# A change to a kernel

A Trainium2 kernel in raw Bass. Each change is traced through the code before it is run; then its result is given, and at the end why.

## The inputs

From the reference program:

~~~python
D_MODEL = 1024
BATCH = 1
SEQ = 1024
DEPTH = 1
HEAD_DIM = 64
N_Q_HEADS = 8
N_KV_HEADS = 2
ATTN_WIDTH = N_Q_HEADS * HEAD_DIM
KV_WIDTH = N_KV_HEADS * HEAD_DIM
CONV_WIDTH = D_MODEL - ATTN_WIDTH
MIX_WIDTH = ATTN_WIDTH + CONV_WIDTH
CONV_KERNEL = 31
WINDOW = 128
BLOCK = 128
ROPE_THETA = 10000.0
EPS = 1e-6
IN_WIDTH = ATTN_WIDTH + 2 * KV_WIDTH + ATTN_WIDTH + 2 * CONV_WIDTH + CONV_WIDTH
kernel_name = "hybrid_swa_sink_conformer_adaln"
_drawn_inputs = setup_inputs
def setup_inputs(seed: int = 0) -> dict:
    key = jax.random.key(seed)
    ks = jax.random.split(key, 16)
    f32 = jnp.float32
    n = lambda k, shape, s: jax.random.normal(k, shape, f32) * s
    return {
        "x": n(ks[0], (BATCH, SEQ, D_MODEL), 1.0),
        "c": n(ks[1], (BATCH, D_MODEL), 1.0),
        "w_ada": n(ks[2], (DEPTH, D_MODEL, 3 * D_MODEL), 0.5 * D_MODEL ** -0.5),
        "b_ada": n(ks[3], (DEPTH, 3 * D_MODEL), 0.02),
        "norm_w": 1.0 + n(ks[4], (DEPTH, D_MODEL), 0.02),
        "w_in": n(ks[5], (DEPTH, D_MODEL, IN_WIDTH), D_MODEL ** -0.5),
        "q_norm_w": 1.0 + n(ks[6], (DEPTH, HEAD_DIM), 0.02),
        "k_norm_w": 1.0 + n(ks[7], (DEPTH, HEAD_DIM), 0.02),
        "sinks": n(ks[8], (DEPTH, N_Q_HEADS), 0.5),
        "conv_w": n(ks[9], (DEPTH, CONV_KERNEL, CONV_WIDTH), CONV_KERNEL ** -0.5),
        "conv_b": n(ks[10], (DEPTH, CONV_WIDTH), 0.02),
        "ln_w": 1.0 + n(ks[11], (DEPTH, CONV_WIDTH), 0.02),
        "ln_b": n(ks[12], (DEPTH, CONV_WIDTH), 0.02),
        "w_out": n(ks[13], (DEPTH, MIX_WIDTH, D_MODEL), MIX_WIDTH ** -0.5),
    }
def setup_inputs(seed=0):
    import zlib
    import numpy as np
    out = dict(_drawn_inputs(seed))
    spreads = {}
    factors = {'b_ada': 7.04,
     'norm_w': 8.0,
     'q_norm_w': 8.0,
     'k_norm_w': 8.0,
     'sinks': 64.0,
     'conv_b': 26.486,
     'ln_w': 39.335,
     'ln_b': 40.595}
    for name, (base, spread) in spreads.items():
        noise = np.random.default_rng([zlib.crc32(name.encode()), seed]).standard_normal(out[name].shape)
        drawn = base * np.exp(spread * noise) if base else spread * noise
        out[name] = __import__('jax').numpy.asarray(drawn.astype(out[name].dtype))
    for name, factor in factors.items():
        out[name] = (out[name] * factor).astype(out[name].dtype)
    return out
~~~

## The kernel

This version passes the check below. Parts that the changes do not touch are left out, as marked.

~~~python
from contextlib import ExitStack
import numpy as np
import concourse.bass as bass
from concourse import mybir
F32 = mybir.dt.float32
F32R = mybir.dt.float32r
U8 = mybir.dt.uint8
ALU = mybir.AluOpType
ACT = mybir.ActivationFunctionType
AX = mybir.AxisListType
P = 128
D = 1024
S = 1024
HALF = 512
KT = D // P
NT = S // P
DH = 64
# ... lines 18 to 20 left out
TAPS = 31
PAD = TAPS - 1
ZW = S + 32
NCT = 4
EPS = 1e-6
FILL = -1.0e38
U = 256
Q0, K0, GA0, A0, G0, GB0 = 0, 512, 768, 1280, 1792, 2304
def build(nc, x, c, w_ada, b_ada, norm_w, w_in, q_norm_w, k_norm_w, sinks,
          conv_w, conv_b, ln_w, ln_b, w_out, rope_rows, out):
    base = 16512
    def at(name, shape, dtype, offset):
        return nc.alloc_sbuf_tensor_at(name, [P] + shape, dtype, offset=base + offset)
    H_AT, W_AT, RAW_AT, XG_AT, C_AT, S_AT = 0, 65536, 131072, 143360, 176128, 201216
    Z_AT = W_AT
    h = at("h", [2, KT, S], F32R, H_AT)
    wts = at("wts", [4, 2, KT, U], F32R, W_AT)
    sel0 = at("sel0", [NH, P], F32, Z_AT)
    pcur = [at("pcur0", [GRP, P], F32, Z_AT + 4096), at("pcur1", [GRP, P], F32, XG_AT + 24576)]
    pprev = [at("pprev0", [GRP, P], F32, Z_AT + 6144), at("pprev1", [GRP, P], F32, XG_AT + 26624)]
# ... lines 41 to 46 stand in the diff
    junk = at("junk", [D], F32, Z_AT + 6656)
    ada_acc = at("ada_acc", [2, 2, 2 * P], F32, Z_AT + 10752)
    gdiag = at("gdiag", [NT, P], F32, Z_AT + 8192)
    raw = at("raw", [3, 1024], F32, RAW_AT)
    xs = at("xs", [NT, D], F32, XG_AT)
    att = at("att", [NCT, S], F32, XG_AT)
    gb = at("gb", [NCT, S], F32, XG_AT + 16384)
    gacc = at("gacc", [D], F32, XG_AT + 16384)
    sel1 = at("sel1", [NH, P], F32, XG_AT + 16384 + 12288)
    xr = at("xr", [NT, D], F32, XG_AT)
    z = at("z", [NCT, ZW], F32, C_AT)
    cacc = at("cacc", [2, S], F32, C_AT + 4 * 4 * ZW)
    slab = at("slab", [3, KT, 2, P], F32, C_AT)
    lnbuf = at("lnbuf", [2, ZW], F32, C_AT + 2 * 4 * ZW)
    v = at("v", [5, P], F32, S_AT)
    qT = at("qT", [GRP, P], F32, S_AT + 2560)
    kT = at("kT", [2, P], F32, S_AT + 4608)
    ropr = at("ropr", [P], F32, S_AT + 5632)
    tab = at("tab", [2, 2, NKV, DH], F32, S_AT + 6144)
    gbc = at("gbc", [D], F32, S_AT)
    obuf = at("obuf", [2, HALF], F32, S_AT + 4096)
# ... lines 68 to 73 left out
    ident = small("ident", [P])
    ones = small("ones", [P])
# ... lines 76 to 81 left out
    mhalf = small("mhalf", [10])
    cact = small("cact", [KT])
    tiny = small("tiny", [12])
    ssx = small("ssx", [NT])
    rsx = small("rsx", [NT])
# ... lines 87 to 97 left out
    lnc = small("lnc", [4, NCT])
    assert spot[0] <= 229344 - base, spot[0]
    C_C, C_NW, C_SH, C_SC, C_GT, C_CB, C_LW, C_LB = 0, 8, 16, 24, 32, 40, 44, 48
    with ExitStack() as ctx:
        def psum(name, shape):
            return ctx.enter_context(nc.psum_tensor(name, [P] + shape, F32))
        def sem(name):
            return ctx.enter_context(nc.semaphore(name))
        pm = psum("pm", [3, HALF])
        ps = psum("ps", [2, HALF])
        tr = psum("tr", [2, HALF])
        pv = psum("pv", [HALF])
        s_vec, s_cw, s_bc = sem("s_vec"), sem("s_cw"), sem("s_bc")
        s_x = [sem(f"s_x{t}") for t in range(NT)]
        s_slab = [sem(f"s_slab{i}") for i in range(3)]
        s_raw = [sem(f"s_raw{i}") for i in range(3)]
        s_rope = sem("s_rope")
        s_xr = [sem(f"s_xr{t}") for t in range(NT)]
        s_out = sem("s_out")
        g_const, g_rsx, g_lo, g_tab = sem("g_const"), sem("g_rsx"), sem("g_lo"), sem("g_tab")
        g_rs, g_mask, g_rope = sem("g_rs"), sem("g_mask"), sem("g_rope")
        g_blk0, g_ylo, g_fin, g_link = sem("g_blk0"), sem("g_ylo"), sem("g_fin"), sem("g_link")
# ... lines 120 to 126 stand in the diff
        a_link = sem("a_link")
        d_cact, d_xn, d_ada, d_ab, d_hhi, d_hlo = sem("d_cact"), sem("d_xn"), sem("d_ada"), sem("d_ab"), sem("d_hhi"), sem("d_hlo")
        d_glu, d_conv, d_gp, d_gcol, d_ss, d_qn = sem("d_glu"), sem("d_conv"), sem("d_gp"), sem("d_gcol"), sem("d_ss"), sem("d_qn")
        d_cp, d_nmx, d_rden, d_gate, d_ya = sem("d_cp"), sem("d_nmx"), sem("d_rden"), sem("d_gate"), sem("d_ya")
        d_gdiag, d_s23, d_dm, d_var, d_ldiag, d_e, d_v, d_yb, d_o, d_link = (
            sem("d_gdiag"), sem("d_s23"), sem("d_dm"), sem("d_var"), sem("d_ldiag"), sem("d_e"), sem("d_v"),
            sem("d_yb"), sem("d_o"), sem("d_link"))
# ... lines 134 to 143 stand in the diff
        def transfers(u, p):
            src, c0 = units[u]
            if src is w_in:
                return 4 if GA0 <= c0 < A0 else 1
            return 2 if p == 0 else 1
        raw_due = []
        total = [0, 0, 0]
        for r, (kind, i) in enumerate(raws):
            total[r % 3] += 16 * (transfers(*pieces[i]) if kind == "w" else 1)
            raw_due.append(total[r % 3])
        def split_done(u, p=1):
            return pieces.index((u, p)) + 1
# ... lines 156 to 161 stand in the diff
            k0 = 0
            for vec, n in ((c, 8), (norm_w, 8), (b_ada, 24), (conv_b, 4), (ln_w, 4), (ln_b, 4)):
                sp.dma_start(vrows[k0:k0 + n, :], vec[0].rearrange("(r p) -> r p", p=P)).then_inc(s_vec, 16)
                k0 += n
            for t in range(4):
                sp.dma_start(xs[:, t, :], x[0, t * P:(t + 1) * P, :]).then_inc(s_x[t], 16)
            def load_raw(r):
                kind, i = raws[r]
                if r >= 3:
                    was, n = raws[r - 3]
                    sp.wait_ge(g_lo if was == "w" else d_gp, n + 1)
                dst = raw[:, r % 3, :]
                if kind == "g":
                    sp.dma_start(dst, w_ada[0, i * P:(i + 1) * P, 2 * D:3 * D]).then_inc(s_raw[r % 3], 16)
                    return
                u, p = pieces[i]
                src, c0 = units[u]
                if src is w_out and p == 0:
                    for g in range(NKV):
                        sp.dma_start(raw[g * DH:(g + 1) * DH, r % 3, :].rearrange("p (k n) -> p k n", k=4),
                                     src[0, g * 256:(g + 1) * 256, c0:c0 + U].rearrange("(k p) n -> p k n", p=DH)
# ... lines 183 to 195 left out
            def load_slab(k):
                if k >= 3:
                    sp.wait_ge(p_ada, k - 2)
# ... lines 199 to 205 left out
            sp.dma_start(cwrows[0:TAPS, :], conv_w[0]).then_inc(s_cw, 16)
# ... lines 207 to 210 left out
            sp.dma_start(wqk[:, 0, :], q_norm_w.to_broadcast([P, DH])).then_inc(s_bc, 16)
            sp.dma_start(wqk[:, 1, :], k_norm_w.to_broadcast([P, DH])).then_inc(s_bc, 16)
            sp.dma_start(snk[:, :], sinks.to_broadcast([P, NH])).then_inc(s_bc, 16)
            for k in range(3, KT):
                load_slab(k)
            for t in range(4, NT):
                sp.dma_start(xs[:, t, :], x[0, t * P:(t + 1) * P, :]).then_inc(s_x[t], 16)
            def load_rope(t):
                if t:
                    sp.wait_ge(g_tab, t)
                sp.dma_start(ropr[:, :], rope_rows[t * P:(t + 1) * P, :]).then_inc(s_rope, 16)
            r = 4
            while raws[r] != ("w", 12):
                load_raw(r)
                r += 1
            load_rope(0)
            load_raw(r)
            load_raw(r + 1)
            r += 2
            for t in range(1, NT):
                load_rope(t)
# ... lines 232 to 244 stand in the diff
                sp.dma_start(out[0, t * P:(t + 1) * P, n * HALF:(n + 1) * HALF],
                             xr[:, t, n * HALF:(n + 1) * HALF]).then_inc(s_out, 16)
            sp.wait_ge(s_out, 16 * 2 * NT)
        @block.gpsimd
        def _(gp):
            linked = [0]
            def link(ins):
                linked[0] += 1
                ins.then_inc(g_link, 1)
                gp.wait_ge(g_link, linked[0])
            gp.memset(ones[:, :], 1.0).then_inc(g_const, 1)
            gp.memset(mhalf[:, :], -0.5).then_inc(g_const, 1)
            gp.wait_ge(g_const, 2)
            gp.affine_select(out=ident[:, :], in_=ones[:, :], compare_op=ALU.is_equal, fill=0.0,
                             base=0, pattern=[[-1, P]], channel_multiplier=1).then_inc(g_const, 1)
            link(gp.affine_select(out=junk[:, 0:P], in_=ones[:, :], compare_op=ALU.is_gt, fill=0.0,
                                  base=0, pattern=[[1, P]], channel_multiplier=-1))
            gp.tensor_copy(later[:, :], junk[:, 0:P]).then_inc(g_const, 1)
            def rms_x(half):
                gp.wait_ge(a_ssx, 4 * half + 4)
                sl = slice(4 * half, 4 * half + 4)
                link(gp.tensor_scalar(tiny[:, 0:4], ssx[:, sl], 1.0 / D, EPS, ALU.mult, ALU.add))
                gp.tensor_tensor(rsx[:, sl], tiny[:, 0:4], mhalf[:, 0:4], ALU.pow).then_inc(g_rsx, 1)
            def w_lo(i):
                gp.wait_ge(a_hi, i + 1)
                slot, ks = whalf(i)
                gp.tensor_tensor(wts[:, slot, 1, ks, :],
                                 raw[:, raw_at["w", i] % 3, :].rearrange("p (k n) -> p k n", k=4),
                                 wts[:, slot, 0, ks, :].bitcast(F32), ALU.subtract).then_inc(g_lo, 1)
# ... lines 274 to 292 left out
            def rms_qk(t):
# ... lines 294 to 297 left out
                gp.tensor_tensor(rsq[:, :], tiny[:, 0:10], mhalf[:, :], ALU.pow).then_inc(g_rs, 1)
            def rope(t):
# ... lines 300 to 304 left out
                for i, part, grp, n in ((0, q, NKV, GRP), (1, k, 1, NKV)):
                    src = qk[:, part].rearrange("p (g j d) -> p g j d", g=grp, d=DH)
# ... lines 307 to 314 left out
                gp.tensor_tensor(rot1[:, :], rot1[:, :], rot2[:, :], ALU.add).then_inc(g_rope, 1)
# ... lines 316 to 327 left out
            for n in range(12):
# ... lines 329 to 335 left out
                if b2 == 0:
                    gp.wait_ge(a_sel, 2)
                    gp.affine_select(out=sel0[:, :, :], in_=sel0[:, :, :], compare_op=ALU.is_ge, fill=FILL,
                                     base=0, pattern=[[0, NH], [-1, P]], channel_multiplier=1).then_inc(g_blk0, 1)
                if n + 1 < NT:
                    tables(n + 1)
# ... lines 342 to 363 stand in the diff
                gp.wait_ge(s_xr[t], 16)
                sl = slice(n * HALF, (n + 1) * HALF)
                gp.tensor_tensor(xr[:, t, sl], xr[:, t, sl], obuf[:, i % 2, :], ALU.add).then_inc(g_fin, 1)
        @block.tensor
        def _(pe):
            pe.wait_ge(g_const, 4)
            pe.wait_ge(s_vec, 96)
            pe.transpose(pv[:, 0:52], vrows[0:52, :], ident[0:52, 0:52]).then_inc(p_rows, 1)
            def x_transposes(idx):
# ... lines 373 to 377 left out
                for t in range(4):
                    last = pe.transpose(tr[:, k % 2, t * P:(t + 1) * P], xs[:, 4 * half + t, k * P:(k + 1) * P], ident[:, :])
                last.then_inc(p_xT, 1)
            def ada_bank(k):
                return pv if k % 2 == 0 else ps[:, 1, :]
# ... lines 383 to 402 left out
            def channel_step(out, slot, col, half, k):
                sl = slice(half * HALF, (half + 1) * HALF)
# ... lines 405 to 415 left out
            for k in range(KT):
# ... lines 417 to 422 left out
                for bank, slot, col in early:
                    last = channel_step(bank, slot, col, 0, k)
                    if k == KT - 1:
                        last.then_inc(p_main, 1)
# ... lines 427 to 435 left out
            channel_tile(ps[:, 1, :], 1, 0, 1).then_inc(p_main, 1)
            channel_tile(pv[:, :], 0, 0, 1).then_inc(p_main, 1)
            pe.wait_ge(a_tanh, 1)
            channel_tile(pm[:, 0, :], 1, P, 1).then_inc(p_main, 1)
            pe.wait_ge(a_tanh, 2)
            channel_tile(pm[:, 1, :], 0, P, 1).then_inc(p_main, 1)
            def bank(i):
                return pm[:, (i - 6) % 3, :]
            def wait_bank(i):
# ... lines 445 to 451 left out
                elif j < 16:
                    pair, part = (j - 8) // 4, (j - 8) % 4
                    if part < 2:
                        pe.wait_ge(a_tanh, 4 + 2 * pair + part + 1)
                    else:
                        pe.wait_ge(d_glu, 4 + 2 * pair + part - 1)
# ... lines 458 to 462 left out
            for pair in range(2):
                for slot in (2, 0):
                    if pair == 0:
                        pe.wait_ge(g_lo, split_done(2 if slot == 2 else 3))
                    for half in range(2):
# ... lines 468 to 470 left out
                        last.then_inc(p_main, 1)
# ... lines 472 to 477 left out
            def transpose_qk(b):
# ... lines 479 to 487 left out
                pe.transpose(tr[:, 1, 0:P], rot1[:, 512:640], ident[:, :]).then_inc(p_T, 1)
            def scores(b, jj):
# ... lines 490 to 495 left out
                if 2 * (b - 1) + jj > 0:
                    pe.wait_ge(d_cp, 2 * (b - 1) + jj)
# ... lines 498 to 516 left out
            def times_v(b, g):
                pe.wait_ge(g_mask, 2 * b + g + 1)
                pe.wait_ge(a_v, b + 1)
                if b:
                    pe.wait_ge(a_att, b)
# ... lines 522 to 527 left out
                last.then_inc(p_PV, 1)
# ... lines 529 to 545 left out
            for t in range(NT):
                ts = slice(t * P, (t + 1) * P)
                for part in range(2):
                    i = 16 + 2 * t + part
                    for k in range(KT):
                        if t == 0 and part == 1 and k % 4 == 0:
                            pe.wait_ge(g_lo, split_done(6, k // 4))
                        attention_step(t, part * KT + k)
                        if k == 0:
                            wait_bank(i)
                        if part == 0:
                            o = bank(i).rearrange("p (s n) -> p s n", s=2)
                            w_hi, w_lo = wts[:, 2:4, 0, k, :], wts[:, 2:4, 1, k, :]
                        else:
                            o = bank(i)[:, 0:256]
                            w_hi, w_lo = wts[:, 1, 0, k, :], wts[:, 1, 1, k, :]
                        x_hi, x_lo = h[:, 0, k, ts], h[:, 1, k, ts]
                        pe.matmul(o, x_hi, w_hi, start=(k == 0), stop=False)
                        pe.matmul(o, x_hi, w_lo, start=False, stop=False)
                        last = pe.matmul(o, x_lo, w_hi, start=False, stop=(k == KT - 1))
                    last.then_inc(p_main, 1)
            def gate_row():
                pe.wait_ge(d_gdiag, 1)
                pe.wait_ge(a_pt, 2 * NT)
# ... lines 570 to 626 stand in the diff
                                         start=True, stop=True)
                    last.then_inc(p_bc, 1)
            for i in range(2 * NT):
                if i >= 5:
                    pe.wait_ge(d_o, i - 4)
# ... lines 632 to 639 stand in the diff
        def _(act):
            linked = [0]
            def link(ins):
                linked[0] += 1
                ins.then_inc(a_link, 1)
                act.wait_ge(a_link, linked[0])
            act.wait_ge(p_rows, 1)
            act.activation(cols[:, :], pv[:, 0:52], ACT.Copy).then_inc(a_cols, 1)
            act.wait_ge(a_cols, 1)
            act.activation(cact[:, :], cols[:, C_C:C_C + KT], ACT.Tanh, scale=0.5).then_inc(a_cols, 1)
            def sum_x(t):
# ... lines 651 to 653 left out
                act.activation(junk[:, :], xs[:, t, :], ACT.Square, accum_out=ssx[:, t:t + 1]).then_inc(a_ssx, 1)
            def w_hi(i):
# ... lines 656 to 658 left out
                if free[u]:
                    act.wait_ge(p_main, free[u])
                slot, ks = whalf(i)
                act.activation(wts[:, slot, 0, ks, :], raw[:, r % 3, :].rearrange("p (k n) -> p k n", k=4),
                               ACT.Copy).then_inc(a_hi, 1)
            def modulate(idx):
# ... lines 665 to 670 left out
                act.activation(h32[:, idx % 2, :], tr[:, idx % 2, :], ACT.Identity, scale=modA[:, k:k + 1],
                               bias=modB[:, k:k + 1]).then_inc(a_h32, 1)
# ... lines 673 to 678 left out
            act.activation(cw[:, :, :], pv[:, 64:192].rearrange("p (i t) -> p i t", t=32)[:, :, 0:TAPS], ACT.Copy,
                           scale=0.5).then_inc(a_cols, 1)
# ... lines 681 to 688 left out
            def tanh_g(i, half, src, use):
                act.wait_ge(p_main, use + 1)
                act.activation(z[:, i, PAD + half * HALF:PAD + (half + 1) * HALF], src, ACT.Tanh,
                               scale=0.5).then_inc(a_tanh, 1)
# ... lines 693 to 709 left out
            def squares_v(t):
                act.wait_ge(p_main, 16 + 2 * t + 2)
# ... lines 712 to 714 left out
                if t >= 5:
                    act.wait_ge(p_PV, 2 * (t - 4) + 2)
# ... lines 717 to 720 left out
                act.activation(v[:, t % 5, :], bank(17 + 2 * t)[:, P:2 * P], ACT.Copy, scale=0.5).then_inc(a_v, 1)
            def copy_pt(b, g):
                act.wait_ge(p_PT, 2 * b + g + 1)
                if b:
                    act.wait_ge(p_PV, 2 * b + g - 1)
                act.activation(pcur[g][:, :, :], tr[:, g, :].rearrange("p (j n) -> p j n", j=GRP), ACT.Copy).then_inc(a_pt, 1)
# ... lines 727 to 737 left out
            def copy_qk(b):
# ... lines 739 to 742 left out
                act.activation(kT[:, b % 2, :], tr[:, 1, 0:P], ACT.Copy).then_inc(a_qT, 1)
            def copy_scores(b, jj):
# ... lines 745 to 748 left out
                src = ps[:, :, :].rearrange("p g (j s n) -> p (g j) s n", j=2, s=2)[:, :, b % 2, :]
                act.activation(s[:, 4 * jj:4 * jj + 4, :], src, ACT.Copy).then_inc(a_sel, 1)
# ... lines 751 to 756 left out
            def copy_att(b):
                act.wait_ge(p_PV, 2 * b + 2)
                act.activation(att[:, :, b * P:(b + 1) * P], pv[:, :].rearrange("p (j n) -> p j n", j=GRP),
                               ACT.Copy).then_inc(a_att, 1)
            def tanh_gate(m, half):
                i = 32 + 2 * m + half
                act.wait_ge(p_main, i + 1)
                if m < NCT:
                    if m == 0:
                        act.wait_ge(d_gcol, 1)
                    if m == 2:
                        act.wait_ge(p_PV, 16)
# ... lines 769 to 771 left out
                else:
                    if m > NCT:
                        act.wait_ge(d_ya, 2 * (m - NCT - 1) + half + 1)
                    dst = obuf[:, half, :]
                act.activation(dst, bank(i), ACT.Tanh, scale=0.5).then_inc(a_tanh, 1)
            for n in range(16):
# ... lines 778 to 793 left out
                if 0 <= b4 < NT:
                    copy_att(b4)
                if n == 11:
                    tanh_gate(2, 0)
                    tanh_gate(2, 1)
                if 0 <= b3 < NT:
# ... lines 800 to 805 stand in the diff
                    w_hi(2 * n)
                    w_hi(2 * n + 1)
                if n == 12:
                    w_hi(22)
                    w_hi(23)
                if n == 13:
                    act.wait_ge(p_gbc, 1)
                    act.wait_ge(p_PV, 16)
# ... lines 814 to 844 stand in the diff
            def link(ins):
                linked[0] += 1
                ins.then_inc(d_link, 1)
                dve.wait_ge(d_link, linked[0])
            dve.wait_ge(a_cols, 2)
            link(dve.scalar_tensor_tensor(out=cact[:, :], in0=cact[:, :], scalar=1.0, in1=cols[:, C_C:C_C + KT],
                                          op0=ALU.add, op1=ALU.mult))
            dve.tensor_scalar(cact[:, :], cact[:, :], 0.5, None, ALU.mult).then_inc(d_cact, 1)
            dve.tensor_scalar(bs1[:, :], cols[:, C_SC:C_SC + KT], 1.0, None, ALU.add)
            for i, (c0, f) in enumerate(((C_LW, 0.5), (C_LB, 0.5), (C_LW, 0.25), (C_LB, 0.25))):
                last = dve.tensor_scalar(lnc[:, i, :], cols[:, c0:c0 + NCT], f, None, ALU.mult)
            last.then_inc(d_cact, 1)
            def normalize_x(t):
                dve.tensor_scalar(xs[:, t, :], xs[:, t, :], rsx[:, t:t + 1], None, ALU.mult).then_inc(d_xn, 1)
            def ada_sums(k):
# ... lines 860 to 864 left out
                for i in range(3):
                    for ch in range(2):
                        ct = 3 * ch + i
                        acc = ada_acc[:, k % 2, ch, :]
                        src = slab[:, k % 3, ct, :, :].rearrange("p a n -> p (a n)")
                        if i == 0:
                            ins = dve.tensor_scalar(acc, src, cact[:, ct:ct + 1], None, ALU.mult)
                        else:
                            dve.wait_ge(d_ada, 6 * k + 2 * i + ch - 1)
                            ins = dve.scalar_tensor_tensor(out=acc, in0=src, scalar=cact[:, ct:ct + 1], in1=acc,
                                                           op0=ALU.mult, op1=ALU.add)
                        ins.then_inc(d_ada, 1)
            def ada_finish(k):
                dve.wait_ge(p_ada, k + 1)
                b = pv if k % 2 == 0 else ps[:, 1, :]
                dve.scalar_tensor_tensor(out=modA[:, k:k + 1], in0=b[:, 1:2], scalar=bs1[:, k:k + 1],
                                         in1=cols[:, C_NW + k:C_NW + k + 1], op0=ALU.add, op1=ALU.mult).then_inc(d_ab, 1)
                dve.tensor_tensor(modB[:, k:k + 1], b[:, 0:1], cols[:, C_SH + k:C_SH + k + 1], ALU.add).then_inc(d_ab, 1)
            def split_h(idx):
                half, k = idx // KT, idx % KT
                sl = slice(half * HALF, (half + 1) * HALF)
                dve.wait_ge(a_h32, idx + 1)
                dve.tensor_copy(h[:, 0, k, sl], h32[:, idx % 2, :]).then_inc(d_hhi, 1)
                dve.wait_ge(d_hhi, idx + 1)
                dve.tensor_tensor(h[:, 1, k, sl], h32[:, idx % 2, :], h[:, 0, k, sl].bitcast(F32),
                                  ALU.subtract).then_inc(d_hlo, 1)
# ... lines 891 to 909 left out
            def glu(i, half, src, use, n_tanh):
                dve.wait_ge(p_main, use + 1)
                dve.wait_ge(a_tanh, n_tanh)
                sl = slice(PAD + half * HALF, PAD + (half + 1) * HALF)
                dve.scalar_tensor_tensor(out=z[:, i, sl], in0=z[:, i, sl], scalar=1.0, in1=src,
                                         op0=ALU.add, op1=ALU.mult).then_inc(d_glu, 1)
            done = [0]
            def conv(n):
                for s in range(done[0], done[0] + n):
                    g, j = s // TAPS, s % TAPS
                    if j == 0:
                        dve.wait_ge(d_link, linked[0])
                        dve.wait_ge(d_glu, 4 * g + 4)
                        if g == 1:
                            dve.wait_ge(d_conv, 2 * TAPS)
                    for e in range(2):
                        i = 2 * g + e
                        acc = cacc[:, e, :] if g == 0 else z[:, e, 0:S]
                        src = z[:, i, j:j + S]
                        if j == 0:
                            ins = dve.tensor_scalar(acc, src, cw[:, i, 0:1], cols[:, C_CB + i:C_CB + i + 1],
                                                    ALU.mult, ALU.add)
                        else:
                            dve.wait_ge(d_conv, 2 * s + e - 1)
                            ins = dve.scalar_tensor_tensor(out=acc, in0=src, scalar=cw[:, i, j:j + 1], in1=acc,
                                                           op0=ALU.mult, op1=ALU.add)
                        ins.then_inc(d_conv, 1)
                done[0] += n
# ... lines 938 to 940 left out
            glu(0, 1, pv[:, :], 5, 3)
            glu(1, 1, pm[:, 1, :], 7, 4)
            def gate_sum(i):
                r = raw_at["g", i]
                dve.wait_ge(s_raw[r % 3], raw_due[r])
                if i == 0:
                    dve.wait_ge(p_xT, 16)
                    ins = dve.tensor_scalar(gacc[:, :], raw[:, r % 3, :], cact[:, i:i + 1], None, ALU.mult)
                else:
                    dve.wait_ge(d_gp, i)
                    ins = dve.scalar_tensor_tensor(out=gacc[:, :], in0=raw[:, r % 3, :], scalar=cact[:, i:i + 1],
                                                   in1=gacc[:, :], op0=ALU.mult, op1=ALU.add)
                ins.then_inc(d_gp, 1)
            conv(2)
            for i in range(4):
                gate_sum(i)
                conv(1)
            glu(2, 0, pm[:, (10 - 6) % 3, :], 10, 5)
            conv(1)
            gate_sum(4)
            glu(2, 1, pm[:, (11 - 6) % 3, :], 11, 6)
# ... lines 962 to 968 stand in the diff
            dve.wait_ge(p_gcol, 1)
            dve.tensor_tensor(gcol[:, :], tr[:, 0, 0:KT], cols[:, C_GT:C_GT + KT], ALU.add).then_inc(d_gcol, 1)
            def bank(i):
                return pm[:, (i - 6) % 3, :]
            def sum_squares(t):
                dve.wait_ge(a_v, t + 1)
                if t:
                    dve.wait_ge(g_rs, t)
                dve.tensor_reduce(ssq[:, :], rot2[:, :].rearrange("p (h d) -> p h d", d=DH), AX.X, ALU.add).then_inc(d_ss, 1)
            def normalize_qk(t):
                dve.wait_ge(g_rs, t + 1)
                heads = qk[:, :].rearrange("p (h d) -> p h d", d=DH)
                dve.tensor_tensor(heads, heads, rsq[:, :].unsqueeze(2).to_broadcast([P, NH + NKV, DH]),
                                  ALU.mult).then_inc(d_qn, 1)
            def previous_keys(b, jj):
                s = sel1 if b % 2 else sel0
                dve.wait_ge(a_sel, 2 * b + jj + 1)
                src = ps[:, :, :].rearrange("p g (j s n) -> p (g j) s n", j=2, s=2)[:, :, 1 - b % 2, :]
                dve.copy_predicated(s[:, 4 * jj:4 * jj + 4, :], later[:, :].unsqueeze(1).to_broadcast([P, 4, P]),
                                    src).then_inc(d_cp, 1)
            def row_max(b):
# ... lines 990 to 992 left out
                else:
                    dve.wait_ge(d_cp, 2 * b)
                if b:
                    dve.wait_ge(a_exp, b)
                link(dve.tensor_reduce(nmx[:, b % 2, :], s[:, :, :], AX.X, ALU.max, negate=True))
                m = nmx[:, b % 2, :].rearrange("p (jj g jh) -> p jj g jh", jj=2, g=NKV)
                link(dve.tensor_tensor(m, m, nsnk[:, :].rearrange("p (g jj jh) -> p jj g jh", g=NKV, jj=2), ALU.min))
                dve.tensor_tensor(sdiff[:, :].rearrange("p (jj g jh) -> p jj g jh", jj=2, g=NKV), m,
                                  snk[:, :].rearrange("p (g jj jh) -> p jj g jh", g=NKV, jj=2), ALU.add).then_inc(d_nmx, 1)
            def denominators(b):
# ... lines 1003 to 1005 left out
                link(dve.tensor_tensor(psum_p[:, :], psum_p[:, :], esink[:, :], ALU.add))
                dve.reciprocal(rden[:, :], psum_p[:, :]).then_inc(d_rden, 1)
            def gate(m, half):
                i = 32 + 2 * m + half
                sl = slice(half * HALF, (half + 1) * HALF)
                dve.wait_ge(a_tanh, 8 + 2 * m + half + 1)
                dst = gb[:, m, sl] if m < NCT else obuf[:, half, :]
                dve.scalar_tensor_tensor(out=dst, in0=dst, scalar=1.0, in1=bank(i), op0=ALU.add,
                                         op1=ALU.mult).then_inc(d_gate, 1)
                if m >= NCT:
                    j = m - NCT
# ... lines 1017 to 1078 stand in the diff
                dve.wait_ge(p_out, i + 1)
                if i >= 2:
                    dve.wait_ge(g_fin, i - 1)
                dve.tensor_tensor(obuf[:, i % 2, :], obanks[i % 5], gbc[:, n * HALF:(n + 1) * HALF],
                                  ALU.mult).then_inc(d_o, 1)
def rope_table():
    inv = (10000.0 ** (-np.arange(0, DH, 2) / DH)).astype(np.float32)
    ang = np.arange(S, dtype=np.float32)[:, None] * inv[None, :]
# ... lines 1087 to 1090 left out
def kernel(**inputs):
# ... lines 1092 to 1097 left out
    args.append(nc.dram_tensor("out_0", (1, S, D), F32, kind="ExternalOutput").ap())
    build(nc, *args)
    return run_bass_kernel_spmd(nc, [arrays], core_ids=[0]).results[0]["out_0"]
~~~

## The check

Each version is built for the chip and then run in the instruction-level simulator with its race detector on. The run must end, and the outputs must be finite and agree with the reference within bounds. A version can fail by a data race, a semaphore race, a deadlock, NaN or inf, wrong values, a read of memory that it has not written, or a refusal by the build. The simulator fills memory that was never written with NaN and refuses most reads of bytes that still belong to an earlier tile.

## Change 1, to the kernel above

~~~diff
--- before.py
+++ after.py
@@ -41,6 +41,8 @@
     qk = at("qk", [10 * DH], F32, Z_AT + 8192)
     rot1 = at("rot1", [10 * DH], F32, Z_AT + 10752)
     rot2 = at("rot2", [10 * DH], F32, Z_AT + 13312)
+    lnA = at("lnA", [S], F32, Z_AT)
+    lnB = at("lnB", [S], F32, Z_AT + 4096)
     vrows = at("vrows", [P], F32, Z_AT)
     cwrows = at("cwrows", [512], F32, Z_AT + 512)
     h32 = at("h32", [2, HALF], F32, Z_AT + 2560)
@@ -120,7 +122,8 @@
         g_s01, g_rstd = sem("g_s01"), sem("g_rstd")
         p_rows, p_xT, p_ada, p_main = sem("p_rows"), sem("p_xT"), sem("p_ada"), sem("p_main")
         p_gcol, p_gbc, p_T, p_S, p_PT, p_PV = sem("p_gcol"), sem("p_gbc"), sem("p_T"), sem("p_S"), sem("p_PT"), sem("p_PV")
-        p_mean, p_var, p_bc, p_out = sem("p_mean"), sem("p_var"), sem("p_bc"), sem("p_out")
+        p_mean, p_sq, p_var, p_bc, p_out = sem("p_mean"), sem("p_sq"), sem("p_var"), sem("p_bc"), sem("p_out")
+        a_lv = sem("a_lv")
         a_cols, a_ssx, a_h32, a_hi, a_tanh = sem("a_cols"), sem("a_ssx"), sem("a_h32"), sem("a_hi"), sem("a_tanh")
         a_v, a_pt, a_exp, a_qT, a_sel = sem("a_v"), sem("a_pt"), sem("a_exp"), sem("a_qT"), sem("a_sel")
         a_pn, a_att, a_yhi, a_gbc, a_sq, a_ty = sem("a_pn"), sem("a_att"), sem("a_yhi"), sem("a_gbc"), sem("a_sq"), sem("a_ty")
@@ -134,10 +137,10 @@
         units = [(w_in, A0), (w_in, G0), (w_in, G0 + U), (w_in, A0 + U), (w_in, Q0), (w_in, Q0 + U), (w_in, K0),
                  (w_in, GB0), (w_in, GB0 + U), (w_in, GA0), (w_in, GA0 + U),
                  (w_out, U), (w_out, 0), (w_out, 2 * U), (w_out, 3 * U)]
-        slots = [1, 2, 3, 1, 2, 3, 1, 2, 3, 1, 2, 3, 0, 1, 2]
+        slots = [1, 2, 3, 1, 2, 3, 1, 2, 3, 1, 2, 3, 1, 0, 2]
         used = [8, 8, 14, 16, 31, 31, 32, 36, 40, 44, 48]
         free = [0, 0, 0, used[0], used[1], used[2], used[3], used[4], used[5], used[6], used[7],
-                used[8], 0, used[9], used[10]]
+                used[8], used[9], 0, used[10]]
         pieces = [(0, 0), (1, 0), (0, 1), (1, 1)] + [(u, p) for u in range(2, len(units)) for p in range(2)]
         raws = [("w", i) for i in range(10)] + [("g", i) for i in range(KT)] + [("w", i) for i in range(10, len(pieces))]
         raw_at = {key: r for r, key in enumerate(raws)}
@@ -156,6 +159,11 @@
         def whalf(i):
             u, p = pieces[i]
             return slots[u], slice(4 * p, 4 * p + 4)
+        y_order = [(k, half) for k0 in (0, NCT) for half in range(2) for k in range(k0, k0 + NCT)]
+        def y_src(k, sl):
+            return att[:, k, sl] if k < NCT else gb[:, k - NCT, sl]
+        conv_out = [cacc[:, 0, :], cacc[:, 1, :], z[:, 0, 0:S], z[:, 1, 0:S]]
+        sq = [lnbuf[:, 0, 0:S], lnbuf[:, 1, 0:S], lnA[:, :], lnB[:, :]]
         block = ctx.enter_context(nc.Block())
         @block.sync
         def _(sp):
@@ -232,13 +240,10 @@
             while r < len(raws):
                 load_raw(r)
                 r += 1
-                if raws[r - 1] == ("w", 27):
-                    for t in range(4):
-                        sp.wait_ge(g_ylo, 4)
+                if raws[r - 1] == ("w", 28):
+                    for t in range(NT):
+                        sp.wait_ge(g_ylo, 4 + t % 4 + 1 + (8 if t >= 4 else 0))
                         sp.dma_start(xr[:, t, :], x[0, t * P:(t + 1) * P, :]).then_inc(s_xr[t], 16)
-            for t in range(4, NT):
-                sp.wait_ge(g_ylo, t + 1)
-                sp.dma_start(xr[:, t, :], x[0, t * P:(t + 1) * P, :]).then_inc(s_xr[t], 16)
             for i in range(2 * NT):
                 sp.wait_ge(g_fin, i + 1)
                 t, n = i % NT, i // NT
@@ -342,22 +347,21 @@
                 if 7 <= n < 11:
                     w_lo(2 * n)
                     w_lo(2 * n + 1)
+            gp.wait_ge(d_conv, 2 * TAPS)
+            gp.wait_ge(p_PV, 16)
+            gp.tensor_tensor(lnA[:, :], cacc[:, 0, :], cacc[:, 1, :], ALU.add).then_inc(g_s01, 1)
             for i in range(22, 26):
                 w_lo(i)
-            def y_lo(k, src):
-                gp.wait_ge(a_yhi, k + 1)
-                gp.tensor_tensor(h[:, 1, k, :], src, h[:, 0, k, :].bitcast(F32), ALU.subtract).then_inc(g_ylo, 1)
-            gp.wait_ge(d_conv, 4 * TAPS)
-            gp.tensor_tensor(lnbuf[:, 0, 0:S], cacc[:, 0, :], cacc[:, 1, :], ALU.add).then_inc(g_s01, 1)
-            for j in range(NCT):
-                y_lo(j, att[:, j, :])
+            gp.wait_ge(d_var, 1)
+            link(gp.tensor_scalar(tiny[:, 0:8], ssx[:, :], 1.0 / (512 * 32), EPS, ALU.mult, ALU.add))
+            gp.tensor_tensor(rsx[:, :], tiny[:, 0:8], mhalf[:, 0:8], ALU.pow).then_inc(g_rstd, 1)
+            for i, (k, half) in enumerate(y_order):
+                gp.wait_ge(a_yhi, i + 1)
+                sl = slice(half * HALF, (half + 1) * HALF)
+                gp.tensor_tensor(h[:, 1, k, sl], y_src(k, sl), h[:, 0, k, sl].bitcast(F32),
+                                 ALU.subtract).then_inc(g_ylo, 1)
             for i in range(26, 30):
                 w_lo(i)
-            gp.wait_ge(d_var, 1)
-            link(gp.tensor_scalar(tiny[:, 0:8], ssx[:, :], 1.0 / 512, EPS, ALU.mult, ALU.add))
-            gp.tensor_tensor(rsx[:, :], tiny[:, 0:8], mhalf[:, 0:8], ALU.pow).then_inc(g_rstd, 1)
-            for i in range(NCT):
-                y_lo(NCT + i, gb[:, i, :])
             for i in range(2 * NT):
                 gp.wait_ge(d_o, i + 1)
                 t, n = i % NT, i // NT
@@ -570,57 +574,71 @@
                 for half in range(2):
                     last = pe.matmul(tr[:, half, :], ones[:, :], gdiag[:, 4 * half:4 * half + 4, :], start=True, stop=True)
                 last.then_inc(p_gbc, 1)
+            def ln_mean():
+                pe.wait_ge(g_s01, 1)
+                pe.wait_ge(d_s23, 1)
+                pe.wait_ge(d_cp, 14)
+                for half in range(2):
+                    sl = slice(half * HALF, (half + 1) * HALF)
+                    pe.matmul(ps[:, half, :], ones[:, :], lnA[:, sl], start=True, stop=False)
+                    last = pe.matmul(ps[:, half, :], ones[:, :], lnB[:, sl], start=False, stop=True)
+                last.then_inc(p_mean, 1)
+            def ln_squares():
+                pe.wait_ge(a_sq, NCT)
+                pe.wait_ge(d_dm, NCT)
+                for half in range(2):
+                    sl = slice(half * HALF, (half + 1) * HALF)
+                    for ct in range(NCT):
+                        last = pe.matmul(ps[32 * ct:32 * ct + 32, half, :], ones[:, 0:32], sq[ct][:, sl],
+                                         start=True, stop=True)
+                last.then_inc(p_sq, 1)
+            def ln_var():
+                pe.wait_ge(a_lv, 1)
+                pe.wait_ge(a_att, NT)
+                for t in range(NT):
+                    last = pe.matmul(pv[:, t:t + 1], lnA[:, t * P:(t + 1) * P], ones[:, 0:1], start=True, stop=True)
+                last.then_inc(p_var, 1)
             for m in range(2 * NCT):
                 n = NT + m
                 for half in range(2):
                     i = 32 + 2 * m + half
                     for k in range(KT):
                         attention_step(n, half * KT + k)
-                        if m == 5 and half == 0 and k == 0:
+                        if (m, half, k) == (5, 0, 0):
                             gate_row()
+                        if (m, half, k) == (6, 0, 0):
+                            ln_mean()
+                        if (m, half, k) == (7, 0, 0):
+                            ln_squares()
+                        if (m, half, k) == (7, 1, 0):
+                            ln_var()
                         if k == 0:
                             wait_bank(i)
                         if half == 0 and m % 2 == 0 and k % 4 == 0:
                             pe.wait_ge(g_lo, split_done(7 + m // 2, k // 4))
                         last = channel_step(bank(i), (1 + m // 2) % 3, (m % 2) * P, half, k)
                     last.then_inc(p_main, 1)
-            pe.wait_ge(g_s01, 1)
-            pe.wait_ge(d_s23, 1)
-            pe.wait_ge(d_cp, 14)
-            for half in range(2):
-                sl = slice(half * HALF, (half + 1) * HALF)
-                for i in range(2):
-                    last = pe.matmul(ps[:, half, :], ones[:, :], lnbuf[:, i, sl], start=(i == 0), stop=(i == 1))
-            last.then_inc(p_mean, 1)
             obanks = [tr[:, 0, :], tr[:, 1, :], pm[:, 0, :], pm[:, 1, :], pm[:, 2, :]]
             def out_step(i, k):
                 t, n = i % NT, i // NT
                 ts = slice(t * P, (t + 1) * P)
                 o = obanks[i % 5].rearrange("p (s n) -> p s n", s=2)
-                w = [wts[:, 0:4:3, part, k, :] if n == 0 else wts[:, 1:3, part, k, :] for part in range(2)]
+                w = [wts[:, (1 - n):4:2, part, k, :] for part in range(2)]
                 pe.matmul(o, h[:, 0, k, ts], w[0], start=(k == 0), stop=False)
                 pe.matmul(o, h[:, 0, k, ts], w[1], start=False, stop=False)
                 return pe.matmul(o, h[:, 1, k, ts], w[0], start=False, stop=(k == KT - 1))
+            def wait_y(k, half):
+                pe.wait_ge(g_ylo, y_order.index((k, half)) + 1)
             pe.wait_ge(g_lo, split_done(12))
+            pe.wait_ge(a_gbc, 1)
             for i in range(5):
-                if i == 0:
-                    pe.wait_ge(a_gbc, 1)
-                elif i >= 2:
+                if i >= 2:
                     pe.wait_ge(d_gate, 14 + i - 2)
                 for k in range(NCT):
-                    if i == 0:
-                        pe.wait_ge(g_ylo, k + 1)
+                    if i % 4 == 0:
+                        wait_y(k, i // 4)
                     out_step(i, k)
                 if i == 1:
-                    for ct in range(NCT):
-                        pe.wait_ge(a_sq, ct + 1)
-                        if ct == 0:
-                            pe.wait_ge(a_att, NT)
-                        for t in range(NT):
-                            last = pe.matmul(pv[:, t:t + 1], lnbuf[:, ct % 2, t * P:(t + 1) * P], ones[:, 0:1],
-                                             start=(ct == 0 and t == 0), stop=(ct == NCT - 1), skip_group_check=True)
-                        last.then_inc(p_var, 1)
-                if i == 3:
                     pe.wait_ge(d_ldiag, 1)
                     for half in range(2):
                         last = pe.matmul(ps[:, half, :], ones[:, :], lnbuf[:, 0, half * HALF:(half + 1) * HALF],
@@ -632,8 +650,8 @@
                 if i == NT:
                     pe.wait_ge(g_lo, split_done(14))
                 for k in range(NCT if i < 5 else 0, KT):
-                    if i == 0:
-                        pe.wait_ge(g_ylo, k + 1)
+                    if i in (0, 4) and k >= NCT:
+                        wait_y(k, i // 4)
                     last = out_step(i, k)
                 last.then_inc(p_out, 1)
         @block.scalar
@@ -800,6 +818,15 @@
                     normalize(b3)
                 if 0 <= b2 < NT:
                     copy_scores(b2, 1)
+                if n == 14:
+                    for ct in range(NCT):
+                        act.wait_ge(d_dm, ct + 1)
+                        if ct == 2:
+                            act.wait_ge(p_mean, 1)
+                        act.activation(sq[ct], conv_out[ct], ACT.Square).then_inc(a_sq, 1)
+                if n == 15:
+                    act.wait_ge(p_sq, 1)
+                    act.activation(lnA[:, :].rearrange("p (a n) -> p a n", a=2), ps[:, :, :], ACT.Copy).then_inc(a_lv, 1)
                 if n >= 8 and n != 10:
                     tanh_gate(n - 8, 0)
                 if 7 <= n < 11:
@@ -814,31 +841,32 @@
                     act.activation(gbc[:, :].rearrange("p (a n) -> p a n", a=2), tr[:, :, :], ACT.Copy).then_inc(a_gbc, 1)
                     w_hi(24)
                     w_hi(25)
+            def y_hi(i):
+                k, half = y_order[i]
+                sl = slice(half * HALF, (half + 1) * HALF)
+                if i < 8:
+                    act.wait_ge(d_ya, 2 * k + half + 1)
+                    act.wait_ge(p_main, 47 + half)
+                else:
+                    act.wait_ge(d_yb, i - 7)
+                act.activation(h[:, 0, k, sl], y_src(k, sl), ACT.Copy).then_inc(a_yhi, 1)
+            for i in range(4):
+                y_hi(i)
             tanh_gate(7, 1)
-            def y_hi(k, src):
-                act.activation(h[:, 0, k, :], src, ACT.Copy).then_inc(a_yhi, 1)
-            act.wait_ge(p_main, 48)
-            for j in range(NCT):
-                act.wait_ge(d_ya, 2 * j + 2)
-                y_hi(j, att[:, j, :])
-            conv_out = [cacc[:, 0, :], cacc[:, 1, :], z[:, 0, 0:S], z[:, 1, 0:S]]
-            for ct in range(NCT):
-                act.wait_ge(d_dm, ct + 1)
-                if ct == 0:
-                    act.wait_ge(p_mean, 1)
-                if ct >= 2:
-                    act.wait_ge(p_var, ct - 1)
-                act.activation(lnbuf[:, ct % 2, 0:S], conv_out[ct], ACT.Square).then_inc(a_sq, 1)
+            for i in range(4, 8):
+                y_hi(i)
+            for i in range(8):
+                ct, sl = i % NCT, slice((i // NCT) * HALF, (i // NCT + 1) * HALF)
+                act.wait_ge(d_e, i + 1)
+                if i >= 2:
+                    act.wait_ge(d_yb, i - 1)
+                act.activation(sq[1 + 2 * (i % 2)][:, 0:HALF], conv_out[ct][:, sl], ACT.Tanh, scale=lnc[:, 0, ct:ct + 1],
+                               bias=lnc[:, 1, ct:ct + 1]).then_inc(a_ty, 1)
+                if i >= 1:
+                    y_hi(8 + i - 1)
+            y_hi(15)
             for i in range(26, 30):
                 w_hi(i)
-            for ct in range(NCT):
-                act.wait_ge(d_e, ct + 1)
-                if ct >= 1:
-                    act.wait_ge(d_yb, ct)
-                act.activation(lnbuf[:, 1, 0:S], conv_out[ct], ACT.Tanh, scale=lnc[:, 0, ct:ct + 1],
-                               bias=lnc[:, 1, ct:ct + 1]).then_inc(a_ty, 1)
-                act.wait_ge(d_yb, ct + 1)
-                y_hi(NCT + ct, gb[:, ct, :])
         @block.vector
         def _(dve):
             linked = [0]
@@ -962,7 +990,7 @@
             for i in range(5, 8):
                 conv(1)
                 gate_sum(i)
-            conv(2)
+            conv(1)
             glu(3, 0, pm[:, (14 - 6) % 3, :], 14, 7)
             conv(2)
             glu(3, 1, pm[:, (15 - 6) % 3, :], 15, 8)
@@ -1017,62 +1045,81 @@
                     dve.wait_ge(d_gate, 2 * m + half + 1)
                     dve.wait_ge(a_att, NT)
                     dve.tensor_tensor(att[:, j, sl], att[:, j, sl], obuf[:, half, :], ALU.mult).then_inc(d_ya, 1)
-            plan = [3, 3, 1, 1, 1, 1, 1, 1, 1, 1, 1, 1, 3, 3, 0, 0]
-            rest = 2 * TAPS - done[0]
+            def taps(n):
+                conv(min(n, 2 * TAPS - done[0]))
+            def s23():
+                dve.wait_ge(d_conv, 4 * TAPS)
+                dve.wait_ge(p_PV, 16)
+                dve.tensor_tensor(lnB[:, :], conv_out[2], conv_out[3], ALU.add).then_inc(d_s23, 1)
+            def minus_mean():
+                dve.wait_ge(p_mean, 1)
+                for ct in range(NCT):
+                    dve.scalar_tensor_tensor(out=conv_out[ct], in0=ps[:, :, :].rearrange("p a n -> p (a n)"),
+                                             scalar=-1.0 / 512, in1=conv_out[ct], op0=ALU.mult,
+                                             op1=ALU.add).then_inc(d_dm, 1)
+            def variances():
+                dve.wait_ge(p_var, 1)
+                dve.tensor_copy(ssx[:, :], pv[:, 0:NT]).then_inc(d_var, 1)
+                dve.wait_ge(g_rstd, 1)
+                dve.tensor_tensor(lnbuf[:, 0, 0:S].rearrange("p (t n) -> p t n", t=NT),
+                                  ident[:, :].unsqueeze(1).to_broadcast([P, NT, P]),
+                                  rsx[:, :].unsqueeze(2).to_broadcast([P, NT, P]), ALU.mult).then_inc(d_ldiag, 1)
             for n in range(16):
                 t, b2, b3 = n - 1, n - 2, n - 3
+                if n == 0:
+                    taps(3)
+                if n >= 13:
+                    taps(1)
                 if n == 11:
                     gate(2, 0)
                 if n > 8:
                     gate(n - 9, 1)
                 if 0 <= t < NT:
-                    conv(min(1, 2 * TAPS - done[0]))
+                    taps(1)
                     sum_squares(t)
-                    conv(min(1, 2 * TAPS - done[0]))
+                    taps(1)
                     normalize_qk(t)
+                taps(1)
                 if 0 <= b3 < NT:
                     denominators(b3)
                 if 0 <= b2 < NT:
                     if b2:
                         previous_keys(b2, 0)
-                    conv(min(1, 2 * TAPS - done[0]))
+                    taps(1)
                     if b2:
                         previous_keys(b2, 1)
                     row_max(b2)
+                if n >= 10:
+                    taps(2)
+                if n == 14:
+                    minus_mean()
                 if n >= 8 and n != 10:
                     gate(n - 8, 0)
-                conv(min(plan[n], 2 * TAPS - done[0]))
                 if n == 12:
                     dve.wait_ge(p_PT, 16)
                     dve.wait_ge(g_rope, NT)
                     dve.wait_ge(p_T, NT)
                     dve.tensor_tensor(gdiag[:, :, :], ident[:, :].unsqueeze(1).to_broadcast([P, KT, P]),
                                       gcol[:, :].unsqueeze(2).to_broadcast([P, KT, P]), ALU.mult).then_inc(d_gdiag, 1)
-            conv(2 * TAPS - done[0])
+                if n == 13:
+                    conv(2 * TAPS - done[0])
+                    s23()
             gate(7, 1)
-            conv_out = [cacc[:, 0, :], cacc[:, 1, :], z[:, 0, 0:S], z[:, 1, 0:S]]
-            dve.wait_ge(d_conv, 4 * TAPS)
-            dve.tensor_tensor(lnbuf[:, 1, 0:S], conv_out[2], conv_out[3], ALU.add).then_inc(d_s23, 1)
-            dve.wait_ge(p_mean, 1)
-            for ct in range(NCT):
-                dve.scalar_tensor_tensor(out=conv_out[ct], in0=ps[:, :, :].rearrange("p a n -> p (a n)"),
-                                         scalar=-1.0 / 512, in1=conv_out[ct], op0=ALU.mult, op1=ALU.add).then_inc(d_dm, 1)
-            dve.wait_ge(p_var, NCT)
-            dve.tensor_copy(ssx[:, :], pv[:, 0:NT]).then_inc(d_var, 1)
-            dve.wait_ge(g_rstd, 1)
-            dve.tensor_tensor(lnbuf[:, 0, 0:S].rearrange("p (t n) -> p t n", t=NT),
-                              ident[:, :].unsqueeze(1).to_broadcast([P, NT, P]),
-                              rsx[:, :].unsqueeze(2).to_broadcast([P, NT, P]), ALU.mult).then_inc(d_ldiag, 1)
+            variances()
             dve.wait_ge(p_bc, 1)
-            for ct in range(NCT):
-                e = conv_out[ct]
-                dve.wait_ge(a_sq, ct + 1)
-                dve.tensor_tensor(e, e, ps[:, :, :].rearrange("p a n -> p (a n)"), ALU.mult).then_inc(d_e, 1)
-                dve.wait_ge(a_ty, ct + 1)
+            def normed(i):
+                e, sl = conv_out[i % NCT], slice((i // NCT) * HALF, (i // NCT + 1) * HALF)
+                dve.tensor_tensor(e[:, sl], e[:, sl], ps[:, i // NCT, :], ALU.mult).then_inc(d_e, 1)
+            normed(0)
+            for i in range(8):
+                ct, sl = i % NCT, slice((i // NCT) * HALF, (i // NCT + 1) * HALF)
+                if i < 7:
+                    normed(i + 1)
+                e, ty = conv_out[ct][:, sl], sq[1 + 2 * (i % 2)][:, 0:HALF]
+                dve.wait_ge(a_ty, i + 1)
                 link(dve.tensor_scalar(e, e, lnc[:, 2, ct:ct + 1], lnc[:, 3, ct:ct + 1], ALU.mult, ALU.add))
-                link(dve.scalar_tensor_tensor(out=lnbuf[:, 1, 0:S], in0=lnbuf[:, 1, 0:S], scalar=1.0, in1=e,
-                                              op0=ALU.add, op1=ALU.mult))
-                dve.tensor_tensor(gb[:, ct, :], gb[:, ct, :], lnbuf[:, 1, 0:S], ALU.mult).then_inc(d_yb, 1)
+                link(dve.scalar_tensor_tensor(out=ty, in0=ty, scalar=1.0, in1=e, op0=ALU.add, op1=ALU.mult))
+                dve.tensor_tensor(gb[:, ct, sl], gb[:, ct, sl], ty, ALU.mult).then_inc(d_yb, 1)
             obanks = [tr[:, 0, :], tr[:, 1, :], pm[:, 0, :], pm[:, 1, :], pm[:, 2, :]]
             for i in range(2 * NT):
                 n = i // NT
~~~

### Trace

1. The diff, in order.
 - lnA and lnB lie on Z_AT+0..4096 and +4096..8192. Semaphores p_sq and a_lv are added.
 - Unit 12 moves to slot 1 (free used[9]=44) and unit 13 to slot 0 (free 0). y_order, y_src, conv_out and sq are added.
 - SP: x reloads follow raw 28, with new g_ylo counts.
 - GpSimd: the s01 sum goes to lnA, rstd comes before the y split, and the split is in halves.
 - PE: ln_mean, ln_squares and ln_var sit inside the m loop on ps and pv. The output weights become slots 1,3 and 0,2.
 - ACT: squares at n=14, variance copy at n=15, y_hi in halves, tanh in eight pieces.
 - DVE: taps respaced, s23 at n=13, minus_mean at n=14, the finish in eight pieces.

2. Weight slots. A wts slot is 2·8·256·4 = 16384 bytes, high part first. Piece 2u+p belongs to unit u≥2, so 24,25 are unit 12 and 26,27 unit 13. Slots 1,3 hold columns 0 and U: `wts[:, (1 - n):4:2` gives 1,3 for n=0 and 0,2 for n=1, which are columns 2U and 3U. Old slot 1 held unit 9, finished at p_main 44, the new free value. The order matches the output columns.

3. lnA over sel0 and lnB over pcur0/pprev0. Could attention still read them? The lnA writer has `gp.wait_ge(p_PV, 16)` and s23 has `dve.wait_ge(p_PV, 16)`. times_v increments once per (b, g), so 16 is all of them, behind the exponentials and transposes. The s01 source cacc is final at d_conv 62 (31 taps times 2). Those regions are free.

4. Does lnA stall the weight loads? Raw 25 waits on g_lo for piece 22, now behind the s01 sum. Taps in the loop add 4 at n=0, 3 at n=1, then 4 per trip, and n=13 finishes all 62; step 31 is passed far earlier unless the prefix is tiny. Even then, n=13 on DVE needs gate(4,1) and gate(5,0), whose tanhs precede `w_hi(24)` on ACT. No ring forms.

5. w_hi(24) now waits p_main 44, i=43. PE's bank for 43 was i=40, released by gate(4,0) at DVE n=12. ACT can therefore stop there at n=13 safely.

6. ln_mean at m=6 waits g_s01, d_s23 and d_cp 14. d_s23 comes at n=13 after gate(5,0), needing only p_main 43. d_cp 14 also covers ACT's score reads, since previous_keys(7,1) waits a_sel 16. DVE n=14 runs gate(5,1), then minus_mean on p_mean. The placement of tanh_gate(m,1) within ACT's trip is in lines 778–793, left out; the printed gate order presumes it near the start.

7. Squares. sq[0] and sq[1] are lnbuf over z rows 2 and 3, dead after d_conv 124, which s23 awaited before p_mean and d_dm. sq[2] and sq[3] overwrite lnA and lnB; `if ct == 2: act.wait_ge(p_mean, 1)` orders that after the mean matmuls. ln_squares waits a_sq 4 and d_dm 4, so ps is read before it is overwritten.

8. Is the square matmul legal and right? `ps[32 * ct:32 * ct + 32, half, :]` with ones[:, 0:32] has M=32 at starts 0, 32, 64, 96. The Trainium skill allows column tiles at exactly those starts, and its zero region is bank × written quadrants, so the four start=True groups leave each other alone. All use the full 128 rows, so no different row tiles meet in one bank. Summing the copied lnA over 128 partitions counts each total 32 times; `1.0 / (512 * 32)` undoes it.

9. ACT n=15 waits p_sq, raised at m=7 half 0 before wait_bank(46), which needs gate(5,1) from n=14. a_lv then precedes tanh_gate(7,0). ln_var waits a_lv and a_att 8 before writing pv, and wait_bank(47) needs gate(6,0), done at n=14. It advances.

10. After the loop: y_hi(0..3) wait d_ya 1,3,5,7 and p_main 47; the seventh d_ya is gate(7,0), done at n=15. Half 0 of h is last read by i=46, count 47; half 1 by count 48. tanh_gate(7,1) follows, then gate(7,1), variances, d_var. GpSimd waits d_var before any y_lo; does d_var need y_lo? It rests on p_var and gate(7,1), neither of which depends on g_ylo. PE's first output step waits y but p_var is already issued. Closed.

11. p_bc writes ps after a_lv. The diagonal goes to lnbuf[0], last read by ln_squares, and DVE has waited p_var, a later PE increment. The skill has matmuls completing in program order.

12. The removed a_sq wait on DVE: normed overwrites conv_out, which ACT squared. `dve.wait_ge(p_bc, 1)` follows PE's `pe.wait_ge(a_sq, NCT)`, so the order survives.

13. The tanh pipeline, buffers lnbuf[1] and lnB. i=0: d_e 1. i=1: d_e 2, given by normed(1) before DVE waits a_ty 1. i=2 reuses lnbuf[1] after d_yb 1. i=7 needs d_yb 6 and d_e 8, the latter issued in DVE trip 6. y_hi(8+i-1) waits d_yb i. No wait runs ahead of its source.

14. Tail. y_hi(15) waits d_yb 8, so w_hi(26) over lnA and w_hi(27) over lnB come after all users; w_lo(26) over gdiag follows p_gbc, awaited by ACT. Reload xr[t] for t=0 needs att[0] half 1, entry 4: g_ylo 5. For t=4, gb[0] half 1 is entry 12: 13; for t=7, 16. Raw 29 loads after that and after piece 26's g_lo; nothing before g_ylo 16 needs it. PE waits (k,0) at i=0 and (k,1) at i=4, matching t<4 and t≥4. Banks for i=2,3,4 wait d_gate 14,15,16, the releases of i=45,46,47.

15. conv's second group starts on d_glu 8; every printed glu precedes the attention loop, so lowering the earlier `conv(2)` to `conv(1)` only shifts taps.

16. Weighing: no printed line yields a race, a cycle or a wrong number. The riskiest new access is the 96-start column tile in ln_squares, closed by its 32-column width and the allowed start; next is lnA over sel0, closed by `gp.wait_ge(p_PV, 16)`. The remaining doubt is the builder's treatment of that tile and the unseen tanh placement. The forecast is a pass.

Verdict before the run: it passes the check (chance of passing: 82 in 100).

### Result

The version passed the check.

## Why change 1 passed

A near version deadlocked:

~~~text
DeadlockException: Deadlock detected!
simulate(): machine quiescent with 20 timeline(s) still parked — deadlock:
  core 0 I-2440: parked on SemWait { wait: SyncWait { sync_type: semaphore, id: 170, ant_name: Some("a_sq"), wait_mode: sem_ge_imm, wait_value: Some(4), wait_reg: None }, receive_overhead_ns: 12 }
  core 0 I-255: parked on SemWait { wait: SyncWait { sync_type: semaphore, id: 135, ant_name: Some("g_ylo"), wait_mode: sem_ge_imm, wait_value: Some(5), wait_reg: None }, receive_overhead_ns: 0 }
[cut]
~~~

From that version to this one:

~~~diff
--- before.py
+++ after.py
@@ -819,4 +819,13 @@
                 if 0 <= b2 < NT:
                     copy_scores(b2, 1)
+                if n == 14:
+                    for ct in range(NCT):
+                        act.wait_ge(d_dm, ct + 1)
+                        if ct == 2:
+                            act.wait_ge(p_mean, 1)
+                        act.activation(sq[ct], conv_out[ct], ACT.Square).then_inc(a_sq, 1)
+                if n == 15:
+                    act.wait_ge(p_sq, 1)
+                    act.activation(lnA[:, :].rearrange("p (a n) -> p a n", a=2), ps[:, :, :], ACT.Copy).then_inc(a_lv, 1)
                 if n >= 8 and n != 10:
                     tanh_gate(n - 8, 0)
@@ -833,12 +842,4 @@
                     w_hi(24)
                     w_hi(25)
-                    for ct in range(NCT):
-                        act.wait_ge(d_dm, ct + 1)
-                        if ct == 2:
-                            act.wait_ge(p_mean, 1)
-                        act.activation(sq[ct], conv_out[ct], ACT.Square).then_inc(a_sq, 1)
-                if n == 14:
-                    act.wait_ge(p_sq, 1)
-                    act.activation(lnA[:, :].rearrange("p (a n) -> p a n", a=2), ps[:, :, :], ACT.Copy).then_inc(a_lv, 1)
             def y_hi(i):
                 k, half = y_order[i]
~~~

The tightest place is where ACT waits `d_dm`. DVE raises it in `minus_mean` at n=14, after `gate(5,1)`, which waits `a_tanh` 8+2·5+1+1 = 20. So ACT must issue the tanh of (5,1) before it waits for the first `d_dm`.

That call stands in left-out lines, but the counts place it. `a_tanh` numbers follow (m, half), `tanh_gate(n - 8, 0)` issues (5,0) at n=13 and (6,0) at n=14, and no call is printed between (5,0) and the end of trip 13. (5,1) therefore falls in trip 14, above `copy_scores`, and so above the new `if n == 14:` block.

The near version had the squares at the end of trip 13, after `w_hi(25)`. There ACT waits `d_dm` 1, DVE waits `a_tanh` 20, and ACT would issue that only in trip 14: a cycle. PE can finish i=45, whose bank needs `gate(5,0)`, and then stops in `ln_squares`, which fits the parked wait on `a_sq` 4. SP's wait on `g_ylo` 5 follows. The ACT and DVE waits are likely among the cut lines.

The rule comes from the code: a wait on an in-order queue must not precede the instruction that its producer needs. The near version's `p_sq` copy also moved one trip later; whether its old place alone would block was not run.

On a chip. No chip run of this version is shown, and a pass in the simulator leaves that open.

The trace in hindsight. The forecast was right. Step 6 sets DVE's `gate(5,1)` before `minus_mean` but calls the tanh placement left out and presumes it; the printed counts and calls force it. No step tests ACT's `d_dm` wait at n=14 directly; step 9 tests only `p_sq` and what follows.

Step 4 is false at "then 4 per trip": the code gives 4 for n=2 to 8, 2 at n=9, and 3 at n=10, 11 and 12. Its conclusion stands, since the 62 are complete within n=13.

The run settles, for the simulator, step 16's doubts about the column tile at 96 and the tanh placement.

To carry over. When work that waits on another engine is moved within an unrolled loop, list what that producer does before its increment, and check that the waiting engine has already issued everything those instructions need. Here `d_dm` stood behind `gate(5,1)`, so the squares had to follow the tanh of (5,1).
